# A change to a kernel

A Trainium2 kernel in raw Bass. Each change is traced through the code before it is run; then its result is given, and at the end why.

## The inputs

From the reference program:

~~~python
D_MODEL = 1024
BATCH = 1
SEQ = 256
DEPTH = 1
DEC_BATCH = 8
DEC_SEQ = 1
PAST_LEN = 1024
PAGE_SIZE = 128
R_HEADS = 4
R_DK = 128
R_DV = 256
R_CHUNK = 128
A_HEADS = 8
A_DH = 128
MOBA_BLOCK = 256
MOBA_TOPK = 3
Q_CHUNK = 64
ROPE_THETA = 10000.0
N_GROUPS = 4
EXPERTS_PER_GROUP = 8
N_EXPERTS = N_GROUPS * EXPERTS_PER_GROUP
D_EXPERT = 256
TOP_K_INNER = 2
EPS = 1e-6
R_QK_W = R_HEADS * R_DK
R_V_W = R_HEADS * R_DV
A_W = A_HEADS * A_DH
D_IN = 2 * R_QK_W + 2 * R_V_W + 3 * A_W + 2 * D_MODEL
kernel_name = 'retention_moba_hier_moe_step'
_drawn_inputs = setup_inputs
def setup_inputs(seed: int = 0) -> dict:
    key = jax.random.key(seed)
    ks = jax.random.split(key, 20)
    n_pages = PAST_LEN // PAGE_SIZE
    n_used = DEC_BATCH * n_pages
    n_pool = (n_used * 5 + 3) // 4
    perm = jax.random.permutation(ks[0], n_pool)
    page_table = perm[:n_used].reshape(DEC_BATCH, n_pages).astype(jnp.int32)
    f32 = jnp.float32
    nrm = lambda k, shape, s: jax.random.normal(k, shape, f32) * s
    return {
        'x_prompt': nrm(ks[1], (BATCH, SEQ, D_MODEL), 1.0),
        'x_sample': nrm(ks[2], (DEC_BATCH, DEC_SEQ, D_MODEL), 1.0),
        'cache_k': nrm(ks[3], (DEPTH, n_pool, PAGE_SIZE, A_HEADS, A_DH), 1.0),
        'cache_v': nrm(ks[4], (DEPTH, n_pool, PAGE_SIZE, A_HEADS, A_DH), 1.0),
        'state_ret': nrm(ks[5], (DEPTH, DEC_BATCH, R_HEADS, R_DK, R_DV), 0.1),
        'page_table': page_table,
        'norm_mix': 1.0 + nrm(ks[6], (DEPTH, D_MODEL), 0.02),
        'w_in': nrm(ks[7], (DEPTH, D_MODEL, D_IN), D_MODEL ** -0.5),
        'w_ret_o': nrm(ks[8], (DEPTH, R_V_W, D_MODEL), R_V_W ** -0.5),
        'w_att_o': nrm(ks[9], (DEPTH, A_W, D_MODEL), A_W ** -0.5),
        'w_o': nrm(ks[10], (DEPTH, D_MODEL, D_MODEL), D_MODEL ** -0.5),
        'norm_ffn': 1.0 + nrm(ks[11], (DEPTH, D_MODEL), 0.02),
        'w_router_group': nrm(ks[12], (DEPTH, D_MODEL, N_GROUPS), D_MODEL ** -0.5),
        'b_router_group': nrm(ks[13], (DEPTH, N_GROUPS), 0.01),
        'w_router_expert': nrm(ks[14], (DEPTH, D_MODEL, N_GROUPS, EXPERTS_PER_GROUP), D_MODEL ** -0.5),
        'b_router_expert': nrm(ks[15], (DEPTH, N_GROUPS, EXPERTS_PER_GROUP), 0.01),
        'w_gate': nrm(ks[16], (DEPTH, N_EXPERTS, D_MODEL, D_EXPERT), D_MODEL ** -0.5),
        'w_up': nrm(ks[17], (DEPTH, N_EXPERTS, D_MODEL, D_EXPERT), D_MODEL ** -0.5),
        'w_down': nrm(ks[18], (DEPTH, N_EXPERTS, D_EXPERT, D_MODEL), D_EXPERT ** -0.5),
        'norm_final': 1.0 + nrm(ks[19], (D_MODEL,), 0.02),
    }
def setup_inputs(seed=0):
    import zlib
    import numpy as np
    out = dict(_drawn_inputs(seed))
    spreads = {}
    factors = {'b_router_group': 8.0, 'b_router_expert': 5.99, 'norm_final': 2.826}
    for name, (base, spread) in spreads.items():
        noise = np.random.default_rng([zlib.crc32(name.encode()), seed]).standard_normal(out[name].shape)
        drawn = base * np.exp(spread * noise) if base else spread * noise
        out[name] = __import__('jax').numpy.asarray(drawn.astype(out[name].dtype))
    for name, factor in factors.items():
        out[name] = (out[name] * factor).astype(out[name].dtype)
    return out
~~~

## The kernel

This version passes the check below. Parts that the changes do not touch are left out, as marked.

~~~python
from contextlib import ExitStack
import numpy as np
import concourse.bass as bass
from concourse import mybir
from concourse.alu_op_type import AluOpType as ALU
ACT = mybir.ActivationFunctionType
AX = mybir.AxisListType
F32 = mybir.dt.float32
I32 = mybir.dt.int32
P = 128
DM = 1024
KT = DM // P
S = 256
NB = 8
T = S + NB
RH, RDV = 4, 256
AH, DH = 8, 128
# ... lines 18 to 20 left out
G, EPG = 4, 8
NE = G * EPG
DE = 256
FB = DE // P
CAP = 32
# ... lines 26 to 32 stand in the diff
BIG = 1.0e30
NOWHERE = 4096
SETS = 7
EPS = 1e-6
TOPK = 3
ROWS = (P, P, NB)
_WIDTHS = [("ident", P), ("ones", P), ("upper", P), ("causal", 3 * P), ("rmask", RH * P), ("rdec", RH * P),
           ("kdec", RH), ("rope", 2 * T), ("diag", NB * NB), ("own", AH), ("spread", NB * AH), ("edge", EDGES), ("slot", CAP),
           ("order", NE), ("val", 6), ("tile", XT), ("before", 16), ("after", 16)]
# ... lines 42 to 46 left out
def shape_constants():
# ... lines 48 to 71 left out
    put("tile", np.tile(np.arange(XT), (P, 1)))
# ... lines 73 to 75 left out
    put("before", np.tile((m < n).reshape(1, -1), (P, 1)))
    put("after", np.tile((m > n).reshape(1, -1), (P, 1)))
    put("spread", np.repeat(np.eye(NB), AH, 1), NB)
    return c
LD = [float(np.log(1.0 - 2.0 ** (-5.0 - h))) for h in range(RH)]
RING = 6
# ... lines 82 to 84 left out
N_O = DM // UC
# ... lines 86 to 97 left out
AT = {u: i for i, u in enumerate(UNITS)}
# ... lines 99 to 125 left out
def build(nc, x_prompt, x_sample, cache_k, cache_v, state_ret, page_table, norm_mix, w_in, w_ret_o, w_att_o,
# ... lines 127 to 129 left out
    with ctx:
# ... lines 131 to 134 left out
        def sem(name):
# ... lines 136 to 140 left out
        ring = [ring_all[:, i, :] for i in range(RING)]
# ... lines 142 to 144 left out
        gain = sb("gain", [P, DM])
# ... lines 146 to 149 left out
        xs = sb("xs", [P, 3, DM])
# ... lines 151 to 153 left out
        zdec_all = sb("zdec", [P, 4096])
# ... lines 155 to 172 left out
        st = sb("st", [P, 16])
# ... lines 174 to 217 left out
        down_of = lambda e: last_down if e == NE - 1 else down_w[e % SETS]
        xgT = [gain[:, 512 * i:512 * (i + 1)] for i in range(2)]
# ... lines 220 to 223 left out
        h2n = (gain, rows_a, rows_b)
        fbuf = [ring[i][:, 0:DM] for i in range(4)]
        fsam, fsq = ring[4][0:NB, 0:DM], ring[4][0:NB, DM:2 * DM]
        qrow, krow = zdec[:, 0:DM], zdec[:, DM:2 * DM]
# ... lines 228 to 230 left out
        texp_i = sb("texp_i", [1, XT + 1], I32)
# ... lines 232 to 248 left out
        onA, onB, xB = small(P, 6, CAP), small(P, 6, NE), small(P, 6, XT)
        xA = onA
        posE, wE, xBw, selx = small(P, 3, NE), small(P, 3, NE), small(P, 6, XT), prod
        dest, wrap, xbase = small(P, NT), small(P, NT), small(P, NE)
        xcnt, xtmp, xcnt_b = small(NE, 1), small(NE, 1), small(NE, P)
        xcum, xt2, xexp = small(1, NE), small(1, NE), small(1, XT + 1)
        assert r_at[0] <= 2048
        zps = [pb(f"zps{i}", [P, 512]) for i in range(2)]
        nps = [pb(f"nps{i}", [P, 512]) for i in range(2)]
        bps = pb("bps", [P, 1024])
        mps = pb("mps", [P, 1024])
        accs = [bps, mps]
# ... lines 261 to 264 left out
        (s_x, s_const, s_tab, s_router_in) = map(sem, ("x_in", "const_in", "page_table_in", "router_in"))
        s_ident, s_gT, s_wre, h_sq, h_rs, h_row = map(sem, ("ident_in", "gain_column_in", "router_expert_in", "h_square", "h_rsqrt", "h_root_row"))
        slot_in = [sem(f"slot_in{i}") for i in range(RING)]
        v_soon_in = [sem(f"v_soon_in{i}") for i in range(V_SOON)]
        k_in = [sem(f"k_in{i}") for i in range(KRING)]
        v_used, page_done, dve, acts = map(sem, ("v_used", "page_done", "dve_chain", "act_chain"))
        h_ready, hT_ps, hT_done = map(sem, ("h_ready", "hT_ps", "hT_done"))
        z_ready, zt_done, n_ready, n_done = map(sem, ("z_ready", "zt_done", "n_ready", "n_done"))
        z_free = [sem(f"z_free{i}") for i in range(2)]
        rope_done, pchain = map(sem, ("rope_done", "pool_chain"))
        q_out, v_out = map(sem, ("q_rows_out", "v_rows_out"))
        qb_in = [sem(f"qb_in{i}") for i in range(2)]
        vb_in = [[sem(f"vb_in{i}{c}") for c in range(2)] for i in range(2)]
        out_done = sem("out_done")
        a_S, a_P, a_PT, a_PTc, a_O, a_Oc, a_mx, a_ex = map(sem, (
            "a_S", "a_P", "a_PT", "a_PTc", "a_O", "a_Oc", "a_mx", "a_ex"))
        r_B, r_Bc, r_Bs, r_qd, r_C, r_fin, r_N, r_X, r_Xc, r_silu, r_st = map(sem, (
            "r_B", "r_Bc", "r_Bs", "r_qd", "r_C", "r_fin", "r_N", "r_X", "r_Xc", "r_silu", "r_st"))
        r_root = sem("r_root")
        d_S, d_O, d_mul, d_N, d_X, d_Xc, d_qm = map(sem, (
            "d_S", "d_O", "d_mul", "d_N", "d_X", "d_Xc", "d_qm"))
        st_in = [sem(f"st_in{i}") for i in range(3)]
        st_out = [sem(f"st_out{i}") for i in range(3)]
        f_S, f_mx, f_ex, f_P, f_PT, f_PTc, f_att, f_new, f_nT = map(sem, (
            "f_S", "f_mx", "f_ex", "f_P", "f_PT", "f_PTc", "f_att", "f_new", "f_nT"))
        m_done, h2_out, pw_zero, f_vo, f_own = map(sem, ("m_done", "h2_out", "pw_zero", "f_vo", "f_own"))
        x_T, x_Tc, y_T, wr_done, l_T, l_Tc, t_log, h2_root = map(sem, (
            "x_T", "x_T_copied", "y_T", "router_scaled", "logits_T", "logits_T_copied", "t_log", "h2_root"))
        y_sq, t_oh, t_pos, t_lhs, t_idx, t_e2 = map(sem, (
            "y_square", "t_oh", "t_pos", "t_lhs", "t_idx", "t_e2"))
        t_exp, t_tabs = map(sem, (
            "t_exp", "t_tabs"))
        x_in2 = [sem(f"xg_in{i}") for i in range(2)]
        e_T, e_Tc, e_GU, e_sg, e_ac, e_H, e_Hc, e_D, e_Dc = map(sem, (
            "e_T", "e_Tc", "e_GU", "e_sg", "e_ac", "e_H", "e_Hc", "e_D", "e_Dc"))
        e_pick, e_pickT, e_pickTc, e_S, e_Sc, e_C = map(sem, ("e_pick", "e_pickT", "e_pickTc", "e_S", "e_Sc", "e_C"))
        gu_in = [sem(f"gate_up_in{i}") for i in range(SETS)]
        d_in = [sem(f"down_in{i}") for i in range(SETS)]
# ... lines 303 to 309 stand in the diff
            for t in range(2):
                sp.dma_start(xs[:, t, :], x_prompt[0, P * t:P * (t + 1), :]).then_inc(s_x, 16)
            sp.dma_start(xs[0:NB, 2, :], x_sample.rearrange("b s d -> (b s) d")).then_inc(s_x, 16)
            sp.dma_start(ptab[:, :], page_table.rearrange("b n -> (b n)").rearrange("(o n) -> o n", o=1)).then_inc(s_tab, 16)
            def slot_free(n):
# ... lines 315 to 324 left out
            def col_unit(n, w, c, inner):
                src = w.rearrange("(p k) c -> p k c", k=KT) if inner else w.rearrange("(k p) c -> p k c", p=P)
                unit(n, ring[n % RING][:, :].rearrange("p (k c) -> p k c", k=KT), src[:, :, c:c + UC])
# ... lines 328 to 342 left out
            def value_pages(j, out, signal):
                for k in range(2):
                    pid = sp.value_load(ptab[0:1, 2 * j + k:2 * j + k + 1], min_val=0, max_val=NPOOL - 1)
                    sp.dma_start(out[:, DM * k:DM * (k + 1)],
                                 cache_v[0, bass.ds(pid, 1)].rearrange("o s h d -> (o s) (h d)")).then_inc(signal, 16)
            for n, (kind, j) in enumerate(UNITS):
# ... lines 349 to 352 left out
                elif kind == "v":
                    slot_free(n)
                    value_pages(j, ring[n % RING], slot_in[n % RING])
# ... lines 356 to 369 left out
            def gate_up_in(b, e):
                for a, w in enumerate((w_gate, w_up)):
# ... lines 372 to 404 left out
            def next_down(e):
                sp.wait_ge(e_D, 2 * ((e - SETS) // 4 + 1))
                down_in(e % SETS, e)
            downs = SETS
            for e in range(SETS, NE):
                sp.wait_ge(e_GU, e + 1 - SETS)
# ... lines 411 to 416 left out
            sp.wait_ge(e_D, 2 * ((NE - 2 - SETS) // 4 + 1))
            sp.wait_ge(residual_read, 1)
            for half, signals in enumerate((d_in, None)):
                for e in range(NE - 4, NE):
                    sp.dma_start(down_of(e).rearrange("p (f n) -> p f n", f=FB)[:, :, 512 * half:512 * (half + 1)],
                                 w_down[0, bass.ds(e, 1), :, 512 * half:512 * (half + 1)].rearrange("o (f p) n -> p (o f) n", p=P)
                                 ).then_inc(signals[e % SETS] if signals else d_last, 16)
            sp.wait_ge(t_exp, 1)
            extra = sp.value_load(texp_i[0:1, XT:XT + 1], min_val=0, max_val=XT)
            with sp.If(extra > 0):
                with sp.Fori(0, XT // 2) as j:
                    for a in range(2):
# ... lines 429 to 431 left out
                        sp.wait_ge(e_D, j * 4 + (2 * NQUAD + 2 * a))
                        down_in(a, ex)
                sp.wait_ge(e_GU, NE + XT)
            sp.wait_ge(e_GU, NE)
            sp.dma_start(gain[:, :], norm_final.rearrange("(o d) -> o d", o=1).partition_broadcast(P)
                         .rearrange("p o d -> p (o d)")).then_inc(fgain, 16)
            for n, t in enumerate((0, 1)):
                sp.wait_ge(o_x[t], 1)
                sp.dma_start(y_prompt[0, P * t:P * (t + 1), :], fbuf[2 + t]).then_inc(o_w, 16)
            sp.wait_ge(o_w, 48)
        @block.gpsimd
        def _(pool):
            link_n = [0]
            def link(ins):
                link_n[0] += 1
                ins.then_inc(pchain, 1)
                pool.wait_ge(pchain, link_n[0])
# ... lines 449 to 455 left out
            for lo, hi in ((0, 584), (648, DM)):
# ... lines 457 to 487 left out
            pool.dma_start(v_rows, dret[:, DM:2 * DM]).then_inc(v_out, 16)
# ... lines 489 to 510 left out
            for p in range(NPAIR):
# ... lines 512 to 515 left out
            pool.wait_ge(t_exp, 1)
            extra = pool.value_load(texp_i[0:1, XT:XT + 1], min_val=0, max_val=XT)
            pool.wait_ge(t_idx, 2)
            with pool.If(extra > 0):
                with pool.Fori(0, XT) as j:
                    pool.wait_ge(e_T, j + NPAIR)
                    pool.tensor_copy(tcol[:, 0:1], tidx_i[:, bass.ds(j + NE, 1)]).then_inc(pchain, 1)
                    pool.wait_ge(pchain, j + (base + 1))
                    pool.sem_inc(past_wait, 1)
                    gather(0, xg[0][0:CAP, :], tcol[0:CAP, 0:1])
# ... lines 526 to 535 stand in the diff
        @block.scalar
        def _(act):
            act.dma_start(gT[:, :], norm_mix.rearrange("o (p k) -> p (o k)", k=KT)).then_inc(s_gT, 16)
            act.dma_start(cst[:, 0:2 * P], consts[:, 0:2 * P]).then_inc(s_ident, 16)
            act.dma_start(cst[:, 2 * P:CW], consts[:, 2 * P:CW]).then_inc(s_const, 16)
            def load_x():
                for t in range(2):
                    act.dma_start(xs[:, t, :], x_prompt[0, P * t:P * (t + 1), :]).then_inc(s_x, 16)
                act.dma_start(xs[0:NB, 2, :], x_sample.rearrange("b s d -> (b s) d")).then_inc(s_x, 16)
            chain = [0]
            def link(ins):
                chain[0] += 1
                ins.then_inc(acts, 1)
                act.wait_ge(acts, chain[0])
# ... lines 550 to 552 left out
            act.activation(qb[0][:, :], xs[:, 1, :], ACT.Square, accum_out=st[:, 13:14]).then_inc(h_sq, 1)
            act.wait_ge(s_gT, 16)
            for k in range(KT):
                act.wait_ge(hT_ps, k + 1)
                act.activation(hT[:, k, :], (zps + nps)[k % 4][:, 0:T], ACT.Copy, scale=gT[:, k:k + 1]).then_inc(hT_done, 1)
# ... lines 558 to 562 left out
            def rows_of(j, q):
                act.wait_ge(n_ready, j + 1)
                ps = nps[j % 2][:, 0:384].rearrange("p (t d) -> p t d", t=3)
# ... lines 566 to 568 left out
                elif q < 24:
                    copy(zatt[:, :, c:c + P], ps[:, 0:2, :]).then_inc(n_done, 1)
                    copy(zdec[0:NB, c:c + P], ps[0:NB, 2, :]).then_inc(n_done, 1)
                elif q < 32:
                    a, r = COL["kdec"][0], q - 28
                    for t in range(2):
                        act.activation(kdd[:, t, r, :], ps[:, t, :], ACT.Copy, scale=cst[:, a + r:a + r + 1]).then_inc(n_done, 1)
# ... lines 576 to 581 left out
            def own_copy(m):
# ... lines 583 to 587 left out
                z, ps = zt[m % 2], zps[m % 2]
                if m in ROTATED:
                    scale = DH ** -0.5 if m < 8 or 24 <= m < 28 else 1.0
                    act.activation(z[:, :], ps[:, 0:T], ACT.Copy, scale=scale)
                    act.activation(zs[m % 2][0:64, :], ps[64:128, 0:T], ACT.Copy, scale=scale)
                    act.activation(zs[m % 2][64:128, :], ps[0:64, 0:T], ACT.Copy, scale=scale).then_inc(zt_done, 1)
# ... lines 594 to 597 left out
            def next_weights(n):
                src = w_in[0].rearrange("(p k) c -> p k c", k=KT)[:, :, in_column(n):in_column(n) + UC]
                act.dma_start(ring[n % RING][:, :].rearrange("p (k c) -> p k c", k=KT), src).then_inc(slot_in[n % RING], 16)
            def attention(s):
# ... lines 602 to 608 left out
                if k == 1:
                    if h < AH:
                        act.wait_ge(a_mx, h + 1)
                        for t, (lo, hi) in enumerate(((0, 128), (128, 384))):
                            act.activation(sm[:, lo:hi], sm[:, lo:hi], ACT.Exp, bias=st[:, t:t + 1],
                                           accum_out=st[:, 2 + t:3 + t]).then_inc(a_ex, 1)
# ... lines 615 to 617 left out
            def retention(m):
                for r in range(RH):
# ... lines 620 to 626 left out
                    if k == 5:
                        act.wait_ge(r_root, r + 1)
                        for t in range(2):
                            act.activation(zret[:, t, 2048 + RDV * r:2048 + RDV * (r + 1)], lo[:, 256 * t:256 * (t + 1)],
                                           ACT.Identity, bias=gst[:, r % 2, 22 + t:23 + t],
                                           scale=gst[:, r % 2, 18 + t:19 + t]).then_inc(r_N, 1)
                        act.wait_ge(r_fin, r + 1)
                        act.dma_start(ret_prompt[0, 0, r], sfin[r]).then_inc(r_st, 16)
            for m in range(2 * N_IN):
# ... lines 636 to 642 left out
                elif m < 48:
                    copy(retT[:, m - 40, :], zps[m % 2][:, 0:T]).then_inc(zt_done, 1)
                else:
                    act.activation(sigT[:, m - 48, :], zps[m % 2][:, 0:T], ACT.Sigmoid).then_inc(z_free[m % 2], 1)
# ... lines 647 to 654 left out
                if m + 1 in SAMPLE_AT:
                    b = SAMPLE_AT.index(m + 1)
                    act.wait_ge(st_in[b % 3], 16 * (b // 3 + 1))
                    for h in range(RH):
                        act.activation(stt[b % 3][:, h, :], stt[b % 3][:, h, :], ACT.Copy,
                                       scale=float(np.exp(LD[h]))).then_inc(d_mul, 1)
            act.wait_ge(f_mx, 1)
            act.activation(sc64, sc64, ACT.Exp, bias=sm64[:, 2:3], accum_out=sm64[:, 3:4]).then_inc(f_ex, 1)
# ... lines 663 to 671 left out
            for k in range(KT):
                act.wait_ge(x_T, k + 1)
                copy(xT[:, k, :], zps[k % 2][:, 0:T]).then_inc(x_Tc, 1)
            act.wait_ge(r_st, 16 * RH)
            act.wait_ge(v_used, N_V)
            copy(vo, nps[0][:, :]).then_inc(f_vo, 1)
            for k in range(8):
# ... lines 679 to 683 left out
                copy(zt[m % 2][:, :], zps[m % 2][:, 0:T]).then_inc(zt_done, 1)
                if k == 6:
                    act.wait_ge(n_done, 2 * (N_ROWS + 6))
                    for t in (0, 2):
                        act.activation(h2n[t][0:ROWS[t], 0:768], xs[0:ROWS[t], t, 0:768], ACT.Square,
                                       accum_out=st[0:ROWS[t], 6 + t:7 + t]).then_inc(y_sq, 1)
# ... lines 690 to 692 left out
            for t, r in enumerate(ROWS):
                link(act.activation(h2n[t][0:r, :], xs[0:r, t, :], ACT.Copy, scale=st[0:r, 9 + t:10 + t]))
# ... lines 695 to 697 left out
            def silu(par, n):
                act.wait_ge(e_GU, n)
                act.activation(hid[par], nps[par][:, 0:64], ACT.Silu).then_inc(e_sg, 1)
            def h_copy(par, q, i, n, used):
# ... lines 702 to 704 left out
                copy(acT[q % 2][:, 64 * i:64 * (i + 1)], nps[par][:, 256:256 + FB * CAP]).then_inc(e_Hc, 1)
            def y_copy(bank, rows, half, n):
                act.wait_ge(e_D, n)
                copy(ysb[rows, 512 * half:512 * (half + 1)], bank[rows, :]).then_inc(e_Dc, 1)
            def pick_copy(q, rows, n):
                act.wait_ge(e_pickT, n)
# ... lines 711 to 723 stand in the diff
                with act.Fori(0, XT) as j:
                    silu(0, j + (NE + 1))
                    h_copy(0, 0, 0, j + (NE + 1), None)
                    pick_copy(0, CAP, j + (NQUAD + 1))
                    for half in range(2):
                        y_copy(zps[1], slice(0, CAP), half, j * 2 + (2 * NQUAD + half + 1))
# ... lines 730 to 745 stand in the diff
        @block.tensor
        def _(pe):
            pe.wait_ge(s_ident, 16)
            def tr(out, in_, rows):
                return pe.transpose(out, in_, ident[0:rows, 0:rows])
            def all_tiles(ps, src, k):
                for t, r in enumerate(ROWS):
                    mm = tr(ps[:, P * t:P * t + r], src[0:r, t, k:DM:KT], r)
                return mm
            pe.wait_ge(s_x, 48)
            for k in range(KT):
                if k >= 4:
                    pe.wait_ge(hT_done, k - 3)
                all_tiles((zps + nps)[k % 4], xs, k).then_inc(hT_ps, 1)
            pe.wait_ge(h_rs, 1)
            for t, r in enumerate(ROWS):
                mm = pe.matmul(bps[:, P * t:P * t + r], st[0:r, 9 + t:10 + t].to_broadcast([r, P]), ident[0:r, 0:r],
# ... lines 763 to 766 left out
            def features(n, fb, m, rhs):
                if fb == 0:
                    pe.wait_ge(slot_in[n % RING], slot_value(n))
                w = ring[n % RING][:, :].rearrange("p (k c) -> p k c", k=KT)
                for k in range(KT):
                    if m == 0:
                        pe.wait_ge(h_ready, k + 1)
                    mm = pe.matmul(zps[m % 2][:, 0:T], w[:, k, P * fb:P * (fb + 1)], rhs[:, k, :],
                                   start=(k == 0), stop=(k == KT - 1))
                mm.then_inc(z_ready, 1)
            def rows_out(j):
                if j >= 2:
                    pe.wait_ge(n_done, 2 * (j - 1))
                return [nps[j % 2][:, P * t:P * (t + 1)] for t in range(3)]
# ... lines 781 to 796 left out
            def last_rows(k):
                pe.wait_ge(zt_done, 48 + k + 1)
                out = rows_out(N_ROWS + k)
                for t, r in enumerate(ROWS):
# ... lines 801 to 1007 left out
            def tile_rows():
                pe.wait_ge(t_lhs, 4)
                row_table(bps[:, 768:768 + XT], xA, xB)
            def x_tr(par, x_value, copied, picked, rows):
                if copied is not None:
                    pe.wait_ge(e_Tc, copied)
# ... lines 1014 to 1017 left out
                for k in range(KT):
                    at = slice(2 * CAP * par, 2 * CAP * par + rows)
                    mm = pe.transpose(zps[0][:, 2 * CAP * k:2 * CAP * k + rows], xg[par][0:rows, k:DM:KT], ident[at, at])
                mm.then_inc(e_T, 1)
            def gate_up(par, x, b, x_copied, landed):
                pe.wait_ge(e_Tc, x_copied)
                pe.wait_ge(gu_in[b], landed)
                w = gate_up_w[b].rearrange("p a (k f) -> p a k f", k=KT)
                for k in range(KT):
                    for q in range(TILES):
                        f = P * (q % 2) + 64 * (q // 2)
                        mm = pe.matmul(nps[par][CAP * q:CAP * (q + 1), 0:P].rearrange("p (a f) -> p a f", a=2),
# ... lines 1030 to 1032 left out
            def h_tr(par, n):
                pe.wait_ge(e_ac, n)
                pe.sem_inc(past_wait, 1)
                for h in range(2):
                    at = slice(64 * h, 64 * (h + 1))
                    mm = pe.matmul(nps[par][at, 256:256 + 64], hid[par][at, :], ident[at, at], start=True, stop=True,
                                   tile_position=(64 * h, 64 * h))
                mm.then_inc(e_H, 1)
            def down(bank, q, experts, half, h_copied):
                pe.wait_ge(e_Hc, h_copied)
                for b, landed, _ in experts:
                    pe.wait_ge(d_in[b], landed)
                pe.sem_inc(past_wait, 1)
                for f in range(FB):
                    for i, (_, _, w) in enumerate(experts):
                        mm = pe.matmul(bank[CAP * i:CAP * (i + 1), 0:512], acT[q % 2][:, 64 * i + CAP * f:64 * i + CAP * (f + 1)],
                                       w.rearrange("p (f n) -> p f n", f=FB)[:, f, 512 * half:512 * (half + 1)],
                                       start=(f == 0), stop=(f == FB - 1), tile_position=(0, CAP * i), skip_group_check=True)
                mm.then_inc(e_D, 1)
            def pick_turn(q, rows, n, x_copied):
                pe.wait_ge(e_pick, n)
                pe.wait_ge(e_Tc, x_copied)
                pe.sem_inc(past_wait, 1)
                for t, r in enumerate(ROWS):
                    mm = tr(zps[0][0:rows, P * t:P * t + r], pick[q % 2][0:r, t, 0:rows], r)
                mm.then_inc(e_pickT, 1)
            def add_rows(t, q, half, rows):
                return pe.matmul(accs[t][:, 512 * half:512 * (half + 1)], pickT[q % 2][0:rows, P * t:P * (t + 1)],
                                 ysb[0:rows, 512 * half:512 * (half + 1)], start=False, stop=True, skip_group_check=True)
            def sample_rows(bank, q, half, rows):
                pe.matmul(bank[0:NB, :], pickT[q % 2][0:rows, S:T], ysb[0:rows, 512 * half:512 * (half + 1)],
                          start=True, stop=True).then_inc(e_S, 1)
            y_n, s_n = [0], [0]
            def quad_half(q, half):
                pe.wait_ge(e_pickTc, q + 1)
                pe.wait_ge(e_Dc, 2 * q + half + 1)
                for t in range(2):
                    add_rows(t, q, half, P)
                pe.wait_ge(e_Dc, y_n[0])
                if s_n[0]:
                    pe.wait_ge(e_Sc, s_n[0])
                sample_rows(zps[1], q, half, P)
                s_n[0] += 1
            def residual_in():
                pe.wait_ge(t_idx, 2)
                for t in range(2):
                    for half in range(2):
                        mm = pe.matmul(accs[t][:, 512 * half:512 * (half + 1)], ident, xs[:, t, 512 * half:512 * (half + 1)],
                                  start=True, stop=True, skip_group_check=True)
                mm.then_inc(residual_read, 1)
            def pair_x(p):
                x_tr(p % 2, 16 * (p // 2 + 1), p if p >= 1 else None, (p - 1) // 2 if p >= 3 else None, 2 * CAP)
            def expert_gate_up(e):
# ... lines 1086 to 1098 stand in the diff
            pair_x(0)
            for e in range(NE):
# ... lines 1101 to 1109 stand in the diff
                    if at == e:
                        quad_half(q, half)
                if e == 2:
                    tile_base()
                if e == 4:
                    tile_rows()
                if e == 7:
                    residual_in()
            q = NQUAD - 1
            quad_down(q, 0)
# ... lines 1120 to 1127 stand in the diff
            add_rows(0, q, 1, P).then_inc(e_C, 1)
            add_rows(1, q, 1, P).then_inc(e_C, 1)
            pe.wait_ge(t_exp, 1)
            extra = pe.value_load(texp_i[0:1, XT:XT + 1], min_val=0, max_val=XT)
            with pe.If(extra > 0):
                with pe.Fori(0, XT // 2) as j:
                    for a in range(2):
                        x_tr(0, j * 32 + 16 * (a + NPAIR // 2 + 1), j * 2 + (a + NPAIR), j * 2 + (a + NQUAD), CAP)
                        gate_up(0, xgT[0], a, j * 2 + (a + NPAIR + 1), j * 32 + 32 * (-(-NE // SETS) + 1))
                        h_tr(0, j * 2 + (a + NE + 1))
                        pick_turn(0, CAP, j * 2 + (a + NQUAD + 1), j * 2 + (a + NPAIR + 1))
                        pe.wait_ge(e_Sc, j * 4 + (2 * a + 2 * NQUAD))
                        for half in range(2):
                            if half:
                                pe.wait_ge(e_Dc, j * 4 + (2 * a + 2 * NQUAD + 1))
                            down(zps[1], 0, [(a, j * 16 + 16 * (-(-NE // SETS) + 1), down_w[a])], half, j * 2 + (a + NE + 1))
                        pe.wait_ge(e_pickTc, j * 2 + (a + NQUAD + 1))
                        pe.wait_ge(e_Dc, j * 4 + (2 * a + 2 * NQUAD + 2))
                        pe.sem_inc(past_wait, 1)
                        for half in range(2):
                            for t in range(2):
                                mm = add_rows(t, 0, half, CAP)
                            if half:
                                mm.then_inc(e_C, 1)
                            sample_rows((zps, nps)[half][1], 0, half, CAP)
        @block.vector
        def _(v):
            chain = [0]
            def link(ins):
                chain[0] += 1
                ins.then_inc(dve, 1)
                v.wait_ge(dve, chain[0])
# ... lines 1160 to 1171 left out
            link(v.memset(st[:, 14:15], 1.0))
            v.wait_ge(s_x, 48)
            link(v.tensor_tensor_reduce(junkx[:, :], xs[:, 0, :], xs[:, 0, :], 1.0, 0.0, ALU.mult, ALU.add, st[:, 12:13]))
            link(v.tensor_tensor_reduce(junkx[0:NB, :], xs[0:NB, 2, :], xs[0:NB, 2, :], 1.0, 0.0, ALU.mult, ALU.add,
                                        st[0:NB, 14:15]))
            v.wait_ge(h_sq, 1)
            hx, hy, ht = st[:, 12:15], st[:, 9:12], st[:, 6:9]
            link(v.tensor_scalar(hx, hx, 1.0 / DM, EPS, ALU.mult, ALU.add))
# ... lines 1180 to 1197 left out
            def a_max(h):
# ... lines 1199 to 1202 left out
                v.tensor_reduce(st[:, 0:1], sm[:, 0:128], AX.X, ALU.max, negate=True)
                link(v.tensor_reduce(st[:, 1:2], sm[:, 128:384], AX.X, ALU.max, negate=True))
                v.sem_inc(a_mx, 1)
            def a_scale(h):
                v.wait_ge(a_ex, 2 * (h + 1))
                link(v.reciprocal(st[:, 4:6], st[:, 2:4]))
                v.tensor_scalar(sm[:, 0:128], sm[:, 0:128], st[:, 4:5], None, ALU.mult)
                link(v.tensor_scalar(sm[:, 128:384], sm[:, 128:384], st[:, 5:6], None, ALU.mult))
# ... lines 1211 to 1319 left out
            v.tensor_tensor(w1, w1, cc("before", 64), ALU.mult)
            link(v.tensor_tensor(w2, w2, cc("after", 64), ALU.mult))
# ... lines 1322 to 1343 left out
            for k in range(8):
                m = 64 + k
                v.wait_ge(z_ready, m + 1)
                v.tensor_tensor(mT[:, k, :], zps[m % 2][:, 0:T], sigT[:, k, :], ALU.mult).then_inc(z_free[m % 2], 1)
# ... lines 1348 to 1354 left out
            for k in range(8):
                m = 72 + k
                v.wait_ge(z_ready, m + 1)
                v.tensor_tensor(mtmp[k % 2], zps[m % 2][:, 0:T], sigT[:, 8 + k, :], ALU.mult).then_inc(z_free[m % 2], 1)
# ... lines 1359 to 1432 left out
            d, w = rows_from(bps[0:2 * CAP, 768:768 + NE], slice(0, 2 * CAP), 0, NE)
            link(v.tensor_scalar(w, d, T - 0.5, -float(T), ALU.is_gt, ALU.mult))
            for i in range(2):
                at = slice(CAP * i, CAP * (i + 1))
                ins = v.tensor_tensor(tidx_i[at, 0:NPAIR], w[at, i:NE:2], d[at, i:NE:2], ALU.add)
            link(ins)
            v.sem_inc(t_idx, 1)
            d, w = rows_from(bps[:, 768:768 + NE], slice(0, P), 0, NE)
# ... lines 1441 to 1461 left out
            def tile_tables():
                v.wait_ge(t_pos, 3)
                link(v.tensor_copy(xbase, mps[:, 640:640 + NE]))
                link(v.tensor_copy(xexp[:, XT:XT + 1], mps[0:1, 704:705]))
# ... lines 1466 to 1474 left out
                link(v.tensor_tensor(xB, cc("tile").unsqueeze(1).to_broadcast([P, 6, XT]),
                                     tile6.unsqueeze(2).to_broadcast([P, 6, XT]), ALU.is_equal))
                for k in range(2):
                    ins = v.tensor_tensor(xBw[:, 3 * k:3 * k + 3, :], xB[:, 3 * k:3 * k + 3, :],
                                          wk[:, k, :].unsqueeze(2).to_broadcast([P, 3, XT]), ALU.mult)
                link(ins)
                link(v.tensor_tensor(xB, xB, cc("val").unsqueeze(2).to_broadcast([P, 6, XT]), ALU.mult))
                link(v.tensor_tensor(xA, cc("slot").unsqueeze(1).to_broadcast([P, 6, CAP]),
                                     slot6.unsqueeze(2).to_broadcast([P, 6, CAP]), ALU.is_equal))
# ... lines 1484 to 1489 stand in the diff
                link(v.tensor_copy(texp_i[:, :], xexp))
                v.sem_inc(t_exp, 1)
            def tile_rows():
                v.wait_ge(t_tabs, 2)
                d, w = rows_from(bps[:, 768:768 + XT], slice(0, P), NE, NT)
# ... lines 1495 to 1497 left out
            def x_copy(par, n, rows):
                v.wait_ge(e_T, n)
                v.tensor_tensor(xgT[par].rearrange("p (k s) -> p k s", k=KT)[:, :, 0:rows],
                                zps[0][:, :].rearrange("p (k s) -> p k s", k=KT)[:, :, 0:rows],
                                fT[:, :].unsqueeze(2).to_broadcast([P, KT, rows]), ALU.mult).then_inc(e_Tc, 1)
            def hidden(par, n):
                v.wait_ge(e_sg, n)
                v.tensor_tensor(hid[par], hid[par], nps[par][:, 64:128], ALU.mult).then_inc(e_ac, 1)
            def pick_rows(q):
# ... lines 1507 to 1511 left out
                of = slice(4 * q, 4 * (q + 1))
                link(v.tensor_tensor(out, slots, posE[:, :, of].unsqueeze(3).to_broadcast(shape), ALU.is_equal))
                v.tensor_tensor(out, out, wE[:, :, of].unsqueeze(3).to_broadcast(shape), ALU.mult).then_inc(e_pick, 1)
            def sample_add(bank, half, n):
                v.wait_ge(e_S, n)
                at = xs[0:NB, 2, 512 * half:512 * (half + 1)]
                v.tensor_tensor(at, at, bank[0:NB, :], ALU.add).then_inc(e_Sc, 1)
            x_copy(0, 1, 2 * CAP)
            for e in range(NE):
                hidden(e % 2, e + 1)
                if e % 2 == 0 and e // 2 + 1 < NPAIR:
                    x_copy((e // 2 + 1) % 2, e // 2 + 2, 2 * CAP)
                if e == 0:
                    token_weights()
                if e % 4 == 1:
                    pick_rows(e // 4)
                if e == 1:
                    tile_counts()
# ... lines 1530 to 1542 stand in the diff
                with v.Fori(0, XT) as j:
                    x_copy(0, j + (NPAIR + 1), CAP)
                    hidden(0, j + (NE + 1))
                    v.wait_ge(e_pickT, j + NQUAD)
                    v.sem_inc(past_wait, 1)
                    shape = [P, 6, CAP]
                    v.tensor_tensor(selx, xA, xBw[:, :, bass.ds(j, 1)].to_broadcast(shape), ALU.mult).then_inc(e_selx, 1)
                    v.wait_ge(e_selx, j + 1)
                    v.sem_inc(past_wait, 1)
                    v.tensor_tensor(pick[0][:, :, 0:CAP], selx[:, 0:3, :], selx[:, 3:6, :], ALU.add).then_inc(e_pick, 1)
                    for half in range(2):
                        sample_add((zps, nps)[half][1], half, j * 2 + (2 * NQUAD + half + 1))
# ... lines 1555 to 1572 stand in the diff
_OUT = [(1, S, DM), (NB, 1, DM), (1, 1, S, AH, DH), (1, 1, S, AH, DH), (1, 1, RH, P, RDV), (1, NB, 1, AH, DH),
        (1, NB, 1, AH, DH), (1, NB, RH, P, RDV)]
def kernel(**inputs):
    import concourse.bacc as bacc
    from concourse.bass_utils import run_bass_kernel_spmd
# ... lines 1578 to 1585 left out
    for i, shape in enumerate(_OUT):
# ... lines 1587 to 1590 left out
~~~

## The check

Each version is built for the chip and then run in the instruction-level simulator with its race detector on. The run must end, and the outputs must be finite and agree with the reference within bounds. A version can fail by a data race, a semaphore race, a deadlock, NaN or inf, wrong values, a read of memory that it has not written, or a refusal by the build. The simulator fills memory that was never written with NaN and refuses most reads of bytes that still belong to an earlier tile.

## Change 1, to the kernel above

~~~diff
--- before.py
+++ after.py
@@ -26,7 +26,7 @@
 TILES = P // CAP
 NPAIR = NE // 2
 NQUAD = NE // 4
-ADD_AT = {(q, half): 4 * q + 6 + half + 2 * (q == 0) for q in range(NQUAD - 1) for half in range(2)}
+ADD_AT = {(q, half): 4 * q + 6 + half + 2 * (q == 0) for q in range(NQUAD - 2) for half in range(2)}
 EDGES = (T - 1) // CAP
 XT = (2 * T) // (CAP + 1)
 NT = NE + XT
@@ -303,7 +303,7 @@
         o_w, d_last, past_wait = map(sem, ("o_w", "down_last", "past_wait"))
         o_x = [sem(f"o_x{t}") for t in range(3)]
         f_sq, f_gained, f_root, e_selx = map(sem, ("final_square", "final_gained", "final_root", "e_selx"))
-        fgain, residual_read = map(sem, ("fgain", "residual_read"))
+        fgain, residual_read, half_sum, f_again = map(sem, ("fgain", "residual_read", "half_sum", "final_square_again"))
         block = ctx.enter_context(nc.Block())
         @block.sync
         def _(sp):
@@ -526,10 +526,10 @@
                 pool.wait_ge(e_Sc, 2 * NQUAD + 2 * XT)
             pool.wait_ge(e_Sc, 2 * NQUAD)
             pool.wait_ge(fgain, 16)
-            pool.tensor_tensor(fbuf[1][0:NB, :], xs[0:NB, 2, :], gain[0:NB, :], ALU.mult).then_inc(f_gained, 1)
+            pool.tensor_tensor(fbuf[1][0:NB, 0:512], xs[0:NB, 2, 0:512], gain[0:NB, 0:512], ALU.mult).then_inc(f_gained, 1)
             pool.wait_ge(f_root, 1)
             pool.wait_ge(f_gained, 1)
-            pool.tensor_scalar(fsam, fbuf[1][0:NB, :], st[0:NB, 11:12], None, ALU.mult).then_inc(o_x[2], 1)
+            pool.tensor_scalar(fsam[:, 0:512], fbuf[1][0:NB, 0:512], st[0:NB, 11:12], None, ALU.mult).then_inc(o_x[2], 1)
             pool.wait_ge(out_done, 16 * 6)
             for i in range(3):
                 pool.wait_ge(st_out[i], 16 * len(range(i, NB, 3)))
@@ -711,13 +711,23 @@
                 copy(pickT[q % 2][0:rows, :], zps[0][0:rows, 0:T]).then_inc(e_pickTc, 1)
             for e in range(NE):
                 silu(e % 2, e + 1)
-                if e >= 5 and e % 4 in (1, 2):
+                if 5 <= e < NE - 3 and e % 4 in (1, 2):
                     y_copy(zps[1], slice(0, P), e % 4 - 1, 2 * (e // 4 - 1) + e % 4)
+                if e == NE - 3:
+                    y_copy(zps[1], slice(0, P), 0, 2 * NQUAD - 3)
+                    y_copy(zps[0], slice(0, P), 1, 2 * NQUAD - 2)
                 h_copy(e % 2, e // 4, e % 4, e + 1, 2 * (e // 4 - 1) if e >= 8 else None)
                 if e % 4 == 2:
                     pick_copy(e // 4, P, e // 4 + 1)
-            for half, bank in enumerate((zps[1], nps[0])):
-                y_copy(bank, slice(0, P), half, 2 * NQUAD - 1 + half)
+            def square(t, half):
+                at = slice(512 * half, 512 * (half + 1))
+                return act.activation(zdec_all[:, DM * t:DM * (t + 1)][:, at], accs[t][:, at], ACT.Square, scale=1.0 / 32,
+                                      accum_out=st[:, 6 + t + 6 * half:7 + t + 6 * half])
+            y_copy(zps[1], slice(0, P), 0, 2 * NQUAD - 1)
+            for t in range(2):
+                act.wait_ge(half_sum, t + 1)
+                square(t, 0).then_inc(f_sq, 1)
+            y_copy(nps[0], slice(0, P), 1, 2 * NQUAD)
             act.wait_ge(t_exp, 1)
             extra = act.value_load(texp_i[0:1, XT:XT + 1], min_val=0, max_val=XT)
             with act.If(extra > 0):
@@ -730,16 +740,14 @@
                     act.wait_ge(e_C, j + 3)
                     act.wait_ge(e_Sc, j * 2 + (2 * NQUAD + 2))
                     act.sem_inc(past_wait, 1)
-            act.wait_ge(t_exp, 1)
-            def square(t):
+                for t in range(2):
+                    square(t, 0).then_inc(f_again, 1)
+            for t in range(2):
                 act.wait_ge(e_C, t + 1)
-                act.activation((fbuf[0], ring[5][:, 0:DM])[t], accs[t][:, :], ACT.Square,
-                               accum_out=st[:, 12 + t:13 + t]).then_inc(f_sq, 1)
-            square(0)
-            square(1)
+                square(t, 1).then_inc(f_sq, 1)
             act.wait_ge(f_root, 1)
             act.activation(fbuf[2], xs[:, 0, :], ACT.Copy, scale=st[:, 9:10]).then_inc(o_x[0], 1)
-            act.wait_ge(o_x[2], 1)
+            act.wait_ge(o_x[2], 2)
             act.dma_start(y_sample.rearrange("b s d -> (b s) d"), fsam).then_inc(o_w, 16)
             act.wait_ge(o_w, 48)
             act.wait_ge(r_st, 16 * RH)
@@ -1086,13 +1094,16 @@
                 gate_up(e % 2, xgT[e // 2 % 2][:, CAP * (e % 2):], e % SETS, e // 2 + 1, 32 * (e // SETS + 1))
             def quad_down(q, half):
                 last = q == NQUAD - 1 and half == 1
+                turned_bank = q == NQUAD - 2 and half == 1
                 if last:
                     pe.wait_ge(d_last, 64)
-                if y_n[0] and not last:
+                if turned_bank:
+                    pe.wait_ge(e_Tc, NPAIR)
+                elif y_n[0] and not last:
                     pe.wait_ge(e_Dc, y_n[0])
-                if s_n[0]:
+                if s_n[0] and not turned_bank:
                     pe.wait_ge(e_Sc, s_n[0])
-                down(nps[0] if last else zps[1], q, [(e % SETS, 16 * (e // SETS + 1), down_of(e)) for e in range(4 * q, 4 * q + 4)],
+                down(nps[0] if last else zps[0] if turned_bank else zps[1], q, [(e % SETS, 16 * (e // SETS + 1), down_of(e)) for e in range(4 * q, 4 * q + 4)],
                      half, 4 * q + 4)
                 y_n[0] += 1
             pe.wait_ge(t_idx, 1)
@@ -1101,9 +1112,15 @@
                 expert_gate_up(e)
                 if e % 2 == 0 and e // 2 + 1 < NPAIR:
                     pair_x(e // 2 + 1)
-                if e >= 5 and e % 4 in (1, 2):
+                if 5 <= e < NE - 3 and e % 4 in (1, 2):
                     quad_down(e // 4 - 1, e % 4 - 1)
+                if e == NE - 3:
+                    quad_down(NQUAD - 2, 0)
+                    quad_down(NQUAD - 2, 1)
                 h_tr(e % 2, e + 1)
+                if e == NE - 3:
+                    quad_half(NQUAD - 2, 0)
+                    quad_half(NQUAD - 2, 1)
                 if e % 4 == 2:
                     pick_turn(e // 4, P, e // 4 + 1, min(e // 2 + 2, NPAIR))
                 for (q, half), at in ADD_AT.items():
@@ -1120,8 +1137,8 @@
             pe.wait_ge(e_pickTc, NQUAD)
             pe.wait_ge(e_Dc, 2 * NQUAD - 1)
             sample_rows(zps[1], q, 0, P)
-            add_rows(0, q, 0, P)
-            add_rows(1, q, 0, P)
+            add_rows(0, q, 0, P).then_inc(half_sum, 1)
+            add_rows(1, q, 0, P).then_inc(half_sum, 1)
             quad_down(q, 1)
             pe.wait_ge(e_Dc, 2 * NQUAD)
             sample_rows(nps[1], q, 1, P)
@@ -1484,6 +1501,7 @@
                 v.sem_inc(t_lhs, 1)
             def tile_experts():
                 link(v.memset(st[:, 14:15], 1.0))
+                link(v.memset(st[:, 8:9], 1.0))
                 for j in range(XT):
                     link(v.tensor_scalar(xt2[:, 0:NE - 1], xbase[0:1, 1:NE], j + 0.5, None, ALU.is_lt))
                     link(v.tensor_reduce(xexp[:, j:j + 1], xt2[:, 0:NE - 1], AX.X, ALU.add))
@@ -1530,13 +1548,22 @@
                 for (q, half), at in ADD_AT.items():
                     if at == e:
                         sample_add(zps[1], half, 2 * q + half + 1)
+                if e == NE - 3:
+                    sample_add(zps[1], 0, 2 * NQUAD - 3)
+                    sample_add(zps[1], 1, 2 * NQUAD - 2)
                 if e == 3:
                     tile_tables()
                 if e == 5:
                     tile_rows()
                 if e == 9:
                     tile_experts()
+            def sample_square(half, n):
+                v.wait_ge(e_Sc, n)
+                at = slice(512 * half, 512 * (half + 1))
+                link(v.tensor_tensor_reduce(zdec_all[0:NB, 2 * DM:3 * DM][:, at], xs[0:NB, 2, at], xs[0:NB, 2, at], 1.0 / DM, 0.0, ALU.mult, ALU.add,
+                                            st[0:NB, 8 + 6 * half:9 + 6 * half]))
             sample_add(zps[1], 0, 2 * NQUAD - 1)
+            sample_square(0, 2 * NQUAD - 1)
             sample_add(nps[1], 1, 2 * NQUAD)
             extra = v.value_load(texp_i[0:1, XT:XT + 1], min_val=0, max_val=XT)
             with v.If(extra > 0):
@@ -1555,18 +1582,23 @@
                     v.wait_ge(e_C, j + 3)
                     v.wait_ge(e_Sc, j * 2 + (2 * NQUAD + 2))
                     v.sem_inc(past_wait, 1)
-            v.wait_ge(e_Sc, 2 * NQUAD)
+                sample_square(0, 2 * NQUAD + 2 * XT)
+                v.wait_ge(f_again, 2)
             v.wait_ge(fgain, 16)
-            link(v.tensor_tensor_reduce(fsq, xs[0:NB, 2, :], xs[0:NB, 2, :], 1.0, 0.0, ALU.mult, ALU.add, st[0:NB, 14:15]))
-            v.wait_ge(f_sq, 1)
-            link(v.tensor_tensor(xs[:, 0, :], accs[0][:, :], gain[:, :], ALU.mult))
-            v.wait_ge(f_sq, 2)
-            fx, fr, ft = st[:, 12:15], st[:, 9:12], st[:, 6:9]
-            link(v.tensor_scalar(fx, fx, 1.0 / DM, EPS, ALU.mult, ALU.add))
+            for half in range(2):
+                v.wait_ge(f_sq, 1 + 2 * half)
+                v.tensor_tensor(xs[:, 0, 512 * half:512 * (half + 1)], accs[0][:, 512 * half:512 * (half + 1)],
+                                gain[:, 512 * half:512 * (half + 1)], ALU.mult)
+            sample_square(1, 2 * NQUAD)
+            v.wait_ge(f_sq, 4)
+            fx, fr, ft = st[:, 12:15], st[:, 9:12], st[:, 3:6]
+            link(v.scalar_tensor_tensor(out=fx, in0=fx, scalar=EPS, in1=st[:, 6:9], op0=ALU.add, op1=ALU.add))
             roots(fr, fx, ft)
             v.sem_inc(f_root, 1)
             v.scalar_tensor_tensor(out=fbuf[3], in0=accs[1][:, :], scalar=st[:, 10:11], in1=gain[:, :],
                                    op0=ALU.mult, op1=ALU.mult).then_inc(o_x[1], 1)
+            v.scalar_tensor_tensor(out=fsam[:, 512:1024], in0=xs[0:NB, 2, 512:1024], scalar=st[0:NB, 11:12],
+                                   in1=gain[0:NB, 512:1024], op0=ALU.mult, op1=ALU.mult).then_inc(o_x[2], 1)
 _IN = ["x_prompt", "x_sample", "cache_k", "cache_v", "state_ret", "page_table", "norm_mix", "w_in", "w_ret_o", "w_att_o",
        "w_o", "norm_ffn", "w_router_group", "b_router_group", "w_router_expert", "b_router_expert", "w_gate", "w_up",
        "w_down", "norm_final"]
~~~

### Trace

**Step 1. The hunks in order.**
- `ADD_AT` loses quad 6. With NE = 32, NQUAD = 8 and NPAIR = 16 it now covers q = 0..5, ending with (5,0) at e = 26 and (5,1) at e = 27.
- Semaphores `half_sum` and `f_again` are added.
- Pool's final work shrinks to columns 0:512 of `fbuf[1]` and `fsam`.
- ACT at e = 29 copies both halves of quad 6, from `zps[1]` and `zps[0]`. `square(t, half)` writes scratch in `zdec_all` and sums in `st` columns 6, 7, 12, 13. The first halves wait on `half_sum`, and the If repeats them with `f_again`.
- PE gets `turned_bank`, which sends quad 6 half 1 to `zps[0]`. Both downs and both `quad_half` calls of quad 6 sit at e = 29, and `half_sum` rises on the last quad's half-0 adds.
- Vector gets a memset of `st[:, 8:9]`, two `sample_add` calls at e = 29, and `sample_square`, called once before the If, once inside it and once after it. The final sums come in halves, and `fsam[:, 512:1024]` is written by Vector.

**Step 2. Does quad 6 wait in a circle at e = 29?**
- PE runs `quad_down(6, 0)` with y_n = 12 and s_n = 12. It waits for `e_Dc` 12 and `e_Sc` 12, both reached by e = 27, then raises `e_D` to 13.
- `quad_down(6, 1)` waits for `e_Tc` 16. Vector's `x_copy` at e = 28 is the sixteenth (one before the loop, then even e = 0..28), so it is met. `e_D` becomes 14.
- ACT runs `silu(1, 30)`, then y copies on `e_D` 13 and 14, so `e_Dc` reaches 14. Its `h_copy` needs PE's `h_tr`, which PE issues before `quad_half`.
- `quad_half(6, 0)` waits for `e_pickTc` 7 (ACT, e = 26), `e_Dc` 13 then 14, and `e_Sc` 12. `quad_half(6, 1)` waits for `e_Sc` 13, which Vector's first `sample_add` at e = 29 gives after `e_S` 13.
- No circle is seen here.

**Step 3. Is `zps[0]` free for quad 6 half 1, and afterwards?**
- Its earlier users are `pair_x(15)`, consumed at `e_Tc` 16, and `pick_turn(6)` at e = 26, whose wait value `(15 - 1) // 2` = 7 is passed to `x_tr(15)`. The body line that uses it is left out.
- The next writer is `pick_turn(7)` at e = 30. PE has by then passed `e_Dc` 14 inside `quad_half(6, 1)`, so the ACT copy is complete.
- `ysb` is rewritten only after `e_D` 13 and 14. The Trainium skill says matmuls complete in program order, so quad 5's adds are finished reading. `acT[0]` is not overwritten, since e = 28..31 use `acT[1]`.

**Step 4. Do the half sums collide in PSUM or has any weight been overwritten?**
- `accs[t]` is 1024 fp32 wide, so the halves are different 2 KiB banks. ACT squares half 0 of bank t after `half_sum` t + 1, while PE goes on to half 1.
- Vector reads `accs[0]` half 0 after `f_sq` 1 and half 1 after `f_sq` 3. At those moments ACT is at most on `accs[1]`. These banks differ.
- `residual_read` before the last down load suggests that `last_down` reuses `xs`; its definition is left out. Even in that layout, Vector's early write covers columns 0:512, which belong to half 0 and were read by `quad_down(7, 0)`. Columns 512:1024 follow `e_C` 1.
- What else lives in `zdec_all` is left out, so that scratch stays open. The half-0 writes follow `half_sum` or `e_Sc` 15.

**Step 5. Are the statistics right?**
- Scale 1/32 squared is 1/1024, and `sample_square` uses 1.0/DM. The new sum is `fx + EPS + st[:, 6:9]`, columns 12..14 with 6..8.
- Columns 8 and 14 are set to 1.0 on all partitions, so rows above NB are defined. The scratch moves to `st[:, 3:6]`, because 6:9 now holds data.
- `o_x[2]` gets one increment from Pool and one from Vector, and ACT waits for 2. The values are sound.

**Step 6. What do the three calls of `sample_square` do to the Vector chain?**
- The helper ends in `link(v.tensor_tensor_reduce(...))`. The link is
  `chain[0] += 1`, `ins.then_inc(dve, 1)`, `v.wait_ge(dve, chain[0])`.
- `chain[0]` is a Python number, fixed when the code is built. `dve` rises only when the instruction executes.
- Let the link in the first `sample_square(0, 2 * NQUAD - 1)` take the value N. After it `dve` = N.
- Inside `with v.If(extra > 0):` stands `sample_square(0, 2 * NQUAD + 2 * XT)`, at the indentation of the Fori. It takes the value N + 1, and its increment lies inside the branch.
- After the If, `sample_square(1, 2 * NQUAD)` takes N + 2: it raises `dve` by one and then waits for N + 2.
- Branch taken: N, N + 1, N + 2, and the wait is met. Branch skipped: `dve` goes from N to N + 1, and the wait for N + 2 has no further increment to meet it, since all later links are behind it.
- Could something compensate? The printed tail of the If ends at `v.wait_ge(f_again, 2)`, followed by `v.wait_ge(fgain, 16)`. There is no Else and no extra increment. The old loop body used `e_selx` with explicit values and held no link.

**Step 7. Which way does the branch go?**
- `extra` is the number of tiles beyond CAP = 32 rows per expert. T = 264 tokens with two experts each give 528 rows over 32 experts, a mean of 16.5.
- The router biases are about 0.08 and 0.06 against logits of order 1, so the spread per expert is around 4 to 5 rows. A count above 32 is improbable, and `extra` should be 0. The branch is then skipped.

**Step 8. What follows from the stuck Vector?**
- `f_root` is never raised. Pool waits at `f_root`, ACT at `f_root`, and SP at `o_x[0]`.
- The other queues therefore stop as well, and no prompt output is written.

**Step 9. Weighing.**
The reordered quad 6, the bank split and the statistics close on printed lines. The aliasing of `zdec_all` is unseen and only a possible fault. The link inside the conditional is certain to leave `dve` one short whenever no expert overflows, which is the expected input. The forecast is a hang at the `dve` wait in `sample_square(1, 2 * NQUAD)`; a pass would need an overflowing expert.

Verdict before the run: it deadlocks (chance of passing: 5 in 100).

### Result

The version deadlocked.

~~~text
DeadlockException: Deadlock detected!
simulate(): machine quiescent with 6 timeline(s) still parked — deadlock:
  Core 0: DVE waits for an instruction of its own.
  The program has branches, so an instruction said to be still to come may never run.
  Core 0: DVE is stuck at I-8758 (EventSemaphore, just before kernel.py:1595): dve_chain (Sem126) is 272 and must be >= 273. DVE I-8759 (TensorScalarPtr, kernel.py:1595) would add 1, but comes 1 instruction after this wait, on the same engine; 11 more instructions would add to it.
  Core 0: PL is stuck at I-2552 (EventSemaphore, just before kernel.py:532): final_root (Sem250) is 0 and must be >= 1. DVE I-8783 (EventSemaphore, just before kernel.py:1598) would add 1, but comes 13 instructions after I-8758, where DVE is stuck.
  Core 0: ACT is stuck at I-3416 (Activation, kernel.py:749): final_root (Sem250) is 0 and must be >= 1. DVE I-8783 (EventSemaphore, just before kernel.py:1598) would add 1, but comes 13 instructions after I-8758, where DVE is stuck.
  Core 0: PE is stuck at I-8795 (EventSemaphore): barrier_Pool_Activation_PE_DVE_SP_release (Sem97) is 0 and must be >= 1. PL I-8802 (EventSemaphore) would add 4, but comes 7 instructions after I-2552, where PL is stuck.
  Core 0: SP is stuck at I-2232 (DMACopy, kernel.py:440): o_x0 (Sem245) is 0 and must be >= 1. ACT I-3416 (Activation, kernel.py:749) would add 1, but ACT is stuck at it.
~~~

## Trying a fix

Step 6 found this fault: `dve_chain` stays at 272 where the link in `sample_square(1, 2 * NQUAD)` wants 273, since the increment inside the skipped If was counted. The repair keeps that call off `dve` and signals it on `f_again`, which is used only inside the branch.

~~~diff
--- before.py
+++ after.py
@@ -1561,8 +1561,8 @@
                 v.wait_ge(e_Sc, n)
                 at = slice(512 * half, 512 * (half + 1))
-                link(v.tensor_tensor_reduce(zdec_all[0:NB, 2 * DM:3 * DM][:, at], xs[0:NB, 2, at], xs[0:NB, 2, at], 1.0 / DM, 0.0, ALU.mult, ALU.add,
-                                            st[0:NB, 8 + 6 * half:9 + 6 * half]))
+                return v.tensor_tensor_reduce(zdec_all[0:NB, 2 * DM:3 * DM][:, at], xs[0:NB, 2, at], xs[0:NB, 2, at], 1.0 / DM, 0.0, ALU.mult, ALU.add,
+                                              st[0:NB, 8 + 6 * half:9 + 6 * half])
             sample_add(zps[1], 0, 2 * NQUAD - 1)
-            sample_square(0, 2 * NQUAD - 1)
+            link(sample_square(0, 2 * NQUAD - 1))
             sample_add(nps[1], 1, 2 * NQUAD)
             extra = v.value_load(texp_i[0:1, XT:XT + 1], min_val=0, max_val=XT)
@@ -1583,6 +1583,6 @@
                     v.wait_ge(e_Sc, j * 2 + (2 * NQUAD + 2))
                     v.sem_inc(past_wait, 1)
-                sample_square(0, 2 * NQUAD + 2 * XT)
-                v.wait_ge(f_again, 2)
+                sample_square(0, 2 * NQUAD + 2 * XT).then_inc(f_again, 1)
+                v.wait_ge(f_again, 3)
             v.wait_ge(fgain, 16)
             for half in range(2):
@@ -1590,5 +1590,5 @@
                 v.tensor_tensor(xs[:, 0, 512 * half:512 * (half + 1)], accs[0][:, 512 * half:512 * (half + 1)],
                                 gain[:, 512 * half:512 * (half + 1)], ALU.mult)
-            sample_square(1, 2 * NQUAD)
+            link(sample_square(1, 2 * NQUAD))
             v.wait_ge(f_sq, 4)
             fx, fr, ft = st[:, 12:15], st[:, 9:12], st[:, 3:6]
~~~

Both calls outside the If keep consecutive chain values, so `dve` reaches 273 whether or not the branch runs. Inside it, the count of 3 is ACT's two squares plus the sample square, so all three sums are complete before Vector leaves. The remaining risk lies in the tail that the hang hid: the roots, the split `fsam` and the output transfers. Their printed waits close, and a pass is likely. Chance of passing: 88 in 100.

The patched version passed the check.

The run confirms that the unconditional chain closes, and with it the tail that the hang had hidden; the patched version was not run on a chip. The call that the repair takes off `dve` is the one inside the If, `sample_square(0, 2 * NQUAD + 2 * XT)`. The two calls outside it now take 271 and 272, and 273 belongs to the link after them, on `scalar_tensor_tensor`. The branch was skipped in the failing run, so the wait for `f_again` 3 inside it is not shown to have run. By the printed code the Vector chain now counts the same on both paths, and the patch gives up no part of the change. No other printed place shows the same slip.

## Why change 1 failed

The rule comes from the code and the message: a wait that is reached also when a branch is skipped must not ask for a count that includes an increment which only that branch makes. Before the change no printed line of this If held a link; its loop used `e_selx` with explicit values. A chip would stop too (not run): the Trainium skill's page on debugging hangs names unsatisfiable semaphore waits as a cause.

The trace in hindsight. The forecast was right, and step 6 decided it: N, N + 1, N + 2 are 271, 272 and 273.

Step 4 is false in "At those moments ACT is at most on `accs[1]`". After `f_sq` 1, Vector may still be late on `fgain` while ACT goes on to `square(0, 1)`, which reads `accs[0]` columns 512:1024. The banks still differ, so its conclusion holds.

Step 8's "no prompt output is written" is true of `y_prompt` only. ACT had already passed `act.wait_ge(r_st, 16 * RH)`, so `ret_prompt` was written.

Step 4 guessed the place of `last_down`, since that line is left out. Step 7 estimated the routing; the value 272 settles that the branch was skipped. The patched version keeps the `zdec_all` scratch and passed, which closes that doubt for the simulator and the skipped branch only.

To carry over. When a helper that counts semaphore increments in Python is called inside a runtime branch, compute the next wait after the branch for both the taken and the skipped path.
